# A change to a kernel

A Trainium2 kernel in raw Bass. Each change is traced through the code before it is run; then its result is given, and at the end why.

## The inputs

From the reference program:

~~~python
D_MODEL = 2048
BATCH = 1
SEQ = 256
DEPTH = 1
DEC_BATCH = 8
DEC_SEQ = 4
PAST_LEN = 2048
PAGE_SIZE = 128
D_MIX = D_MODEL
D_MLSTM = D_MIX // 2
N_HEADS = 4
HEAD_DIM = D_MLSTM // N_HEADS
D_CONV = D_MIX - D_MLSTM
CONV_WIDTH = 31
D_FF = 5632
CHUNK = 64
EPS = 1e-6
FFN_RES = 0.5
D_IN = 4 * D_MLSTM + 2 * D_CONV + 2 * N_HEADS
kernel_name = "hymba_mlstm_conformerconv_macaron_step"
_drawn_inputs = setup_inputs
def setup_inputs(seed: int = 0) -> dict:
    key = jax.random.key(seed)
    ks = iter(jax.random.split(key, 40))
    nrm = lambda shape, s: jax.random.normal(next(ks), shape, jnp.float32) * s
    gain = lambda shape: 1.0 + nrm(shape, 0.05)
    Lr = DEPTH
    b_f = jnp.broadcast_to(jnp.linspace(3.0, 6.0, N_HEADS, dtype=jnp.float32), (Lr, N_HEADS)) + nrm((Lr, N_HEADS), 0.01)
    return {
        "x_prompt": nrm((BATCH, SEQ, D_MODEL), 1.0),
        "x_sample": nrm((DEC_BATCH, DEC_SEQ, D_MODEL), 1.0),
        "state_mlstm_C": nrm((Lr, DEC_BATCH, N_HEADS, HEAD_DIM, HEAD_DIM), 0.1),
        "state_mlstm_n": nrm((Lr, DEC_BATCH, N_HEADS, HEAD_DIM), 0.1),
        "state_mlstm_m": nrm((Lr, DEC_BATCH, N_HEADS), 1.0),
        "state_conv": nrm((Lr, DEC_BATCH, CONV_WIDTH - 1, D_CONV), 0.5),
        "g_ffn1_pre": gain((Lr, D_MODEL)),
        "w_ffn1_gate": nrm((Lr, D_MODEL, D_FF), D_MODEL ** -0.5),
        "w_ffn1_up": nrm((Lr, D_MODEL, D_FF), D_MODEL ** -0.5),
        "w_ffn1_down": nrm((Lr, D_FF, D_MODEL), D_FF ** -0.5),
        "g_ffn1_post": gain((Lr, D_MODEL)),
        "g_mix_pre": gain((Lr, D_MODEL)),
        "w_in": nrm((Lr, D_MODEL, D_IN), D_MODEL ** -0.5),
        "b_igate": nrm((Lr, N_HEADS), 0.1),
        "b_fgate": b_f,
        "w_dw": nrm((Lr, CONV_WIDTH, D_CONV), CONV_WIDTH ** -0.5),
        "b_dw": nrm((Lr, D_CONV), 0.02),
        "g_conv_ln": gain((Lr, D_CONV)),
        "b_conv_ln": nrm((Lr, D_CONV), 0.02),
        "w_out": nrm((Lr, D_MIX, D_MODEL), D_MIX ** -0.5),
        "g_mix_post": gain((Lr, D_MODEL)),
        "g_ffn2_pre": gain((Lr, D_MODEL)),
        "w_ffn2_gate": nrm((Lr, D_MODEL, D_FF), D_MODEL ** -0.5),
        "w_ffn2_up": nrm((Lr, D_MODEL, D_FF), D_MODEL ** -0.5),
        "w_ffn2_down": nrm((Lr, D_FF, D_MODEL), D_FF ** -0.5),
        "g_ffn2_post": gain((Lr, D_MODEL)),
    }
def setup_inputs(seed=0):
    import zlib
    import numpy as np
    out = dict(_drawn_inputs(seed))
    spreads = {}
    factors = {'b_dw': 3.473, 'b_conv_ln': 7.614, 'g_ffn2_post': 3.455}
    for name, (base, spread) in spreads.items():
        noise = np.random.default_rng([zlib.crc32(name.encode()), seed]).standard_normal(out[name].shape)
        drawn = base * np.exp(spread * noise) if base else spread * noise
        out[name] = __import__('jax').numpy.asarray(drawn.astype(out[name].dtype))
    for name, factor in factors.items():
        out[name] = (out[name] * factor).astype(out[name].dtype)
    return out
~~~

## The kernel

This version passes the check below. Parts that the changes do not touch are left out, as marked.

~~~python
from contextlib import ExitStack
import concourse.bass as bass
import concourse.mybir as mybir
import numpy as np
F32 = mybir.dt.float32
F32R = mybir.dt.float32r
ALU = mybir.AluOpType
ACT = mybir.ActivationFunctionType
AX_X = mybir.AxisListType.X
P = 128
D_MODEL = 2048
D_FF = 5632
SEQ = 256
NB, NT = 8, 4
NS = NB * NT
TOK = SEQ + NS
H, DH = 4, 256
DC = DH // P
D_MLSTM = H * DH
D_CONV = D_MODEL - D_MLSTM
TAPS = 31
# ... lines 22 to 25 left out
CH = 8
SLOTS = 4
# ... lines 28 to 31 left out
LOOK = 3
# ... lines 33 to 39 left out
LAST_BANK = 5
LATE_BANK = (7, 6, 5, 7)
BLOCKS = (0, P, TOK - P)
FIRST = 5
# ... lines 44 to 47 left out
EARLY_P, EARLY_T = FFN_PIECES, FFN_TILES
HEAD_P, HEAD_T = EARLY_P + XC // CH, EARLY_T + 1
# ... lines 50 to 64 left out
MIX = OUT_P - HEAD_P
CONV_AT = (0, 18, 42, 66)
KEYS_AT = (8, 30, 54, 78)
GATE_O_AT = (26, 50, 74, 90)
EARLY = (1, "a0")
GATE_M = 32
# ... lines 71 to 73 left out
QUERY_AT = ((16, 4), (14, 1), (14, 1), (16, 1))
ATTEND_AT = ((17, 5), (15, 5), (15, 5), (17, 5))
# ... lines 76 to 81 stand in the diff
        for n, kind in enumerate(("a0", "b0", "a1", "b1")):
            if (h, kind) != EARLY:
                kinds[CONV_AT[h] // 2 + n] = (h, kind)
        for n, kind in enumerate(("k0", "k1", "v0", "v1", "q0", "q1")):
            kinds[KEYS_AT[h] // 2 + n] = (h, kind)
        for n, kind in enumerate(("o0", "o1")):
            kinds[GATE_O_AT[h] // 2 + n] = (h, kind)
    return kinds
TILE_KINDS = tile_kinds()
def tile_of(h, kind):
    return EARLY_T if (h, kind) == EARLY else HEAD_T + TILE_KINDS.index((h, kind))
# ... lines 93 to 96 left out
def dve_splits(g, i=None):
    if HEAD_P + MIX_FROM + LOOK <= g < HEAD_P + MIX + 8:
        return g - HEAD_P - LOOK in DVE_LO
    if i is None:
        for begin, n in ((0, 0), (EARLY_P, 4), (FFN2_P, 4)):
            if n <= g - begin <= 18:
                return g - begin not in (12, 13)
    return g % 2 == 0
# ... lines 105 to 108 left out
        self.eng, self.sem, self.base, self.k, self.i, self.per = eng, sem, 0, 0, None, 0
# ... lines 110 to 114 left out
        self.base, self.k, self.i, self.per = self.base + self.k, 0, i, per
    def leave(self, times):
        assert self.k == self.per, (self.k, self.per)
        self.base, self.k, self.i, self.per = self.base + self.per * times, 0, None, 0
def hybrid_layer_kernel(nc, stream, x_in, vecs, gate_w, gate_vec, c_in, n_in, conv_in,
                        y_out, cp_out, np_out, cs_out, ns_out, m_out, conv_out):
    with ExitStack() as ctx:
        def sb(name, shape, dt=F32):
            return ctx.enter_context(nc.sbuf_tensor(name, shape, dt))
        def sem(name):
            return ctx.enter_context(nc.semaphore(name))
# ... lines 126 to 142 left out
        scr = sb("scr", [P, 7, TOK])
        arena = [-(-nc.sbuf_base // 32) * 32]
        pad_bytes = -(-4 * PADT // 32) * 32
        def place(name, shape, dt=F32, where=None):
            t = nc.alloc_sbuf_tensor_at(name, shape, dt, offset=where if where is not None else arena[0])
            if where is None:
                arena[0] += -(-4 * int(np.prod(shape[1:])) // 32) * 32
            return t
# ... lines 151 to 159 stand in the diff
        y_at = arena[0]
        y = place("y", [P, XC, TOK])
# ... lines 162 to 166 left out
        qkvo = place("qkvo", [P, 4, DC, TOK])
        yc = place("yc", [P, CC, TOK])
        c_at = arena[0]
        C = place("C", [P, NB, DC, DH])
        lfb = place("lfb", [H, PADT], F32, c_at)
        lfm = place("lfm", [H, PADT], F32, c_at + pad_bytes)
        igp = place("igp", [H, PADT], F32, c_at + 2 * pad_bytes)
        one = place("one", [H, PADT], F32, c_at + 3 * pad_bytes)
# ... lines 175 to 185 stand in the diff
        qw = place("qw", [P, DC, 2, NS])
        assert arena[0] <= y_end, (arena, y_end)
        arena[0] = y_end
        gt = place("gt", [H, 5, TOK], F32, arena[0])
        vm_at = arena[0]
        gwt_at = vm_at + 4 * 5 * TOK
# ... lines 192 to 198 stand in the diff
        prod_at = arena[0]
        prod = place("prod", [P, NT, NB, TAPS])
# ... lines 201 to 214 left out
        turn = place("turn", [P, 2])
        sel = place("sel", [P, NS + H])
        gv = place("gv", [H, 2 + NB])
        mout = place("mout", [H, 1 + NB])
        assert arena[0] <= nc.sbuf_usable_end, (arena, nc.sbuf_usable_end)
# ... lines 220 to 235 stand in the diff
        x_landed = [sem(f"x_landed{n}") for n in range(len(X_GROUPS))]
        half_landed, half_hi, half_lo = sem("half_landed"), sem("half_hi"), sem("half_lo")
# ... lines 238 to 245 left out
        lo_ready = [sem(f"lo_ready{s}") for s in range(SLOTS)]
# ... lines 247 to 264 left out
        hist_landed, sigb_ready, u_ready = sem("hist_landed"), sem("sigb_ready"), sem("u_ready")
        tap_chain, red_ready, prod_ready = sem("tap_chain"), sem("red_ready"), sem("prod_ready")
# ... lines 267 to 274 stand in the diff
        sc_done, st_ready, num_done, rden_ready, ro_ready = (sem("sc_done"), sem("st_ready"), sem("num_done"),
                                                             sem("rden_ready"), sem("ro_ready"))
# ... lines 277 to 290 left out
        turn_ready, sums_ready = sem("turn_ready"), sem("sums_ready")
        v_turned, v_stored, v_landed = sem("v_turned"), sem("v_stored"), sem("v_landed")
        k_turned, k_stored, late_landed = sem("k_turned"), sem("k_stored"), sem("late_landed")
# ... lines 294 to 322 left out
        def _(sp):
# ... lines 324 to 337 left out
            for s in range(SLOTS):
                x_group(5 + s)
                sp.wait_ge(lo_ready[s], 1)
                sp.dma_start(raw[:, s, :], stream[SLOTS + s]).then_inc(landed[s], 16)
            sp.dma_start(vec[:, XC:VEC], vecs[:, XC:VEC]).then_inc(vec_landed, 16)
            sp.dma_start(gwt[:, :, :], gate_w).then_inc(gates_landed, 16)
            with sp.Fori(2, PIECES // SLOTS) as m:
                for s in range(SLOTS):
                    sp.wait_ge(lo_ready[s], m * 1)
                    sp.dma_start(raw[:, s, :], stream[m * SLOTS + s]).then_inc(landed[s], 16)
            for g in range(PIECES // SLOTS * SLOTS, PIECES):
                sp.wait_ge(lo_ready[g % SLOTS], g // SLOTS)
                sp.dma_start(raw[:, g % SLOTS, :], stream[g]).then_inc(landed[g % SLOTS], 16)
# ... lines 351 to 374 left out
        def _(pe):
# ... lines 376 to 380 left out
            def piece_start(g, per, i):
                pe.wait_ge(lo_ready[g % SLOTS], at(g // SLOTS + 1, per // SLOTS, i))
# ... lines 383 to 400 left out
            def project_first(T, g, x_from):
# ... lines 402 to 424 left out
                for k in range(1, XC):
                    blocks = [(t,) + divmod(FIRST * k + t, CH) for t in range(FIRST)]
                    w = [(g + n) % SLOTS for t, n, j in blocks]
                    cols = [slice(j * P, (j + 1) * P) for t, n, j in blocks]
# ... lines 429 to 451 left out
            def token_sums(src, first, last, rest=0):
                for c, lo in enumerate(BLOCKS):
                    if rest and c == 1:
                        pe.wait_ge(sq_rest, rest)
                    mm = pe.matmul(bank[4][:, c:c + 1], src[:, lo:lo + P], ones[:, 0:1],
# ... lines 457 to 459 left out
            def post_norm(stage, banks):
# ... lines 461 to 469 left out
                for b in banks:
                    for c, lo in enumerate(BLOCKS):
                        mm = pe.transpose(bank[b][:, lo:lo + P], nfac[:, c:c + 1].broadcast_to([P, P]), ident[:, :])
                    mm.then_inc(norm_row, 1)
# ... lines 474 to 518 left out
            def gate_parts():
# ... lines 520 to 523 left out
                for r in range(XC // Q_GROUP):
                    for j in range(Q_GROUP):
                        mm = pe.matmul(bank[7][GATE_M * j:GATE_M * (j + 1), 0:TOK], gwt[:, r * Q_GROUP + j, :],
                                       x[:, r * Q_GROUP + j, :], start=r == 0, stop=r == XC // Q_GROUP - 1,
                                       skip_group_check=True, tile_position=(0, GATE_M * j))
                mm.then_inc(gates_part, 1)
            def gate_sums():
                pe.wait_ge(sel_ready, 2)
                pe.wait_ge(gates_kept, 1)
                pe.matmul(bank[7][0:NS + H, 0:TOK], sel[:, :], scr[:, 4, :], start=True, stop=True).then_inc(gates_done, 1)
            def token_columns():
# ... lines 535 to 538 left out
                for t in range(3):
                    mm = pe.matmul(bank[7][:, 2 * H * t:2 * H * (t + 1)], both[:, t * P:(t + 1) * P], turn8,
                                   start=True, stop=True)
                mm.then_inc(colT_done, 1)
            def scores(h):
                pe.wait_ge(tile_evicted, tile_of(h, "q1") + 1)
                pe.wait_ge(keys4_ready, h + 1)
# ... lines 546 to 554 left out
                for c in range(DC):
                    mm = pe.matmul(bank[7][:, SEQ + P:SEQ + P + NS], keys4[:, c, :], q[:, c, SEQ:TOK],
                                   start=(c == 0), stop=(c == DC - 1))
                mm.then_inc(sc_done, 1)
            def query_memory(h):
# ... lines 560 to 564 left out
                for r in range(NB // Q_GROUP):
                    for c in range(DC):
                        for j in range(Q_GROUP):
                            mm = pe.matmul(bank[4][NS * j:NS * (j + 1), 0:DH], qw[:, c, r, :],
# ... lines 569 to 571 left out
                mm.then_inc(qc_done, 1)
            def denominators(h):
                pe.wait_ge(st_ready, h + 1)
                pe.wait_ge(sums_ready, h + 1)
                out = bank[7]
                pe.matmul(out[:, 0:P], ones[:, :], st[:, 0:P], start=True, stop=False, skip_group_check=True)
# ... lines 578 to 584 stand in the diff
                    pe.wait_ge(mix_ready, 2 * h)
# ... lines 586 to 594 stand in the diff
            def update_memory(h, b):
                if b < 2:
# ... lines 597 to 601 left out
                for c in range(DC):
                    mm = pe.matmul(out[:, c * DH:(c + 1) * DH], k4[:, c * P:(c + 1) * P], vm[:, b, :],
                                   start=True, stop=True)
                mm.then_inc(cu_done, 1)
            def prompt_memory(h):
                pe.wait_ge(late_landed, 32)
                if h == 2:
                    pe.wait_ge(rpost_ready, 3)
                if h == 3:
                    pe.wait_ge(late_copied, 1)
# ... lines 612 to 620 stand in the diff
                pe.matmul(bank[4][:, 0:TOK], ones[:, :], ysum[:, :], start=True, stop=True).then_inc(ln_sum, 1)
            def ln_squares():
# ... lines 623 to 625 left out
            def between(p, j):
                for h in range(H):
                    k = p - KEYS_AT[h]
# ... lines 629 to 723 left out
        def _(act):
            def split_hi(g, per=0, i=None):
                if g >= PIECES:
                    return
                act.wait_ge(landed[g % SLOTS], at(16 * (g // SLOTS + 1), 16 * per // SLOTS, i))
                if g >= SLOTS or i is not None:
                    act.wait_ge(piece_done, at(g - 3, per, i))
                act.activation(whi[:, g % SLOTS, :], raw[:, g % SLOTS, :], ACT.Copy).then_inc(hi_ready, 1)
# ... lines 732 to 741 left out
            def early_operands(pre, post):
                act.activation(scr[:, 0, :], x[:, 0, :], ACT.Copy, scale=gain(pre, 0)).then_inc(old_first, 1)
                act.activation(y[:, 1, :], y[:, 1, :], ACT.Copy, scale=gain(post, 1)).then_inc(y_second, 1)
            def x_operands(g, pre, stage, splits):
                n_new, n_x = (XC - 2) * stage, XC * (stage + 1)
                act.wait_ge(norm_row, 2 * stage + 2)
                act.activation(rpost[:, :], bank[5][:, 0:TOK], ACT.Copy).then_inc(rpost_ready, 1)
                for c in range(1, XC):
# ... lines 750 to 752 left out
                    if c == 1:
                        act.wait_ge(x_ready, n_x + 1)
                        act.activation(x[:, 0, :], bank[6][:, 0:TOK], ACT.Copy).then_inc(x_first, 1)
# ... lines 756 to 759 left out
                    act.activation(xh[:, c, :], x[:, c, :], ACT.Copy, scale=gain(pre, c)).then_inc(x_hi, 1)
# ... lines 761 to 764 left out
            def first_operands():
# ... lines 766 to 768 left out
                def high(c):
                    group = [a <= c < b for a, b in X_GROUPS].index(True)
                    act.wait_ge(x_landed[group], 16)
                    act.activation(xh[:, c, :], x[:, c, :], ACT.Copy, scale=gain("g_ffn1_pre", c)).then_inc(x_hi, 1)
# ... lines 773 to 775 left out
                act.activation(whi[:, 0, 0:FIRST * P], raw[:, 0, 0:FIRST * P], ACT.Copy).then_inc(first_hi, 1)
# ... lines 777 to 780 left out
                act.activation(whi[:, 0, FIRST * P:PIECE], raw[:, 0, FIRST * P:PIECE], ACT.Copy).then_inc(hi_ready, 1)
                act.wait_ge(half_landed, 16)
                act.activation(whi[:, 1, 0:HALF], raw[:, 1, 0:HALF], ACT.Copy).then_inc(half_hi, 1)
                act.wait_ge(landed[1], 16)
                act.activation(whi[:, 1, HALF:PIECE], raw[:, 1, HALF:PIECE], ACT.Copy).then_inc(hi_ready, 1)
# ... lines 786 to 794 left out
            def ffn(g, T, f_from, sq_from, norm_at):
                for half, n in enumerate(FF_HALVES):
                    def gate_up(i, T, f, k, before, after):
# ... lines 798 to 802 left out
                        act.activation(scr[:, 2, :], scr[:, f % 2, :], ACT.Sigmoid).then_inc(sig_ready, 1)
# ... lines 804 to 806 left out
                        act.activation(hh[:, k, :], scr[:, 4, :], ACT.Copy).then_inc(h_hi, 1)
# ... lines 808 to 821 left out
                    T, g = T + 2 * n, g + UP_PIECES[half]
# ... lines 823 to 830 stand in the diff
                    if half == 0:
# ... lines 832 to 838 left out
            def last_squares(src):
                act.activation(sq[:, 1, 0:P], src[:, 0:P], ACT.Square).then_inc(sq_ready, 1)
                act.activation(sq[:, 1, P:TOK], src[:, P:TOK], ACT.Square).then_inc(sq_rest, 1)
            def down_body(g, T, tiles, n, per, i, half, sq_from, d0, norm_at):
                t = 0
                for p in range(per):
                    split_hi(g + p + LOOK, per, i)
                    if (p + 1) * CH >= (t + 1) * n:
                        if half == 1:
# ... lines 848 to 852 left out
                            if c < XC - 1:
                                act.wait_ge(tile_evicted, T + t + 1)
                                src = y[:, c, :]
                            else:
                                act.wait_ge(piece_done, g + per)
                                src = bank[LAST_BANK][:, 0:TOK]
                            act.wait_ge(ssq_added, SQ_BUFS + sq_from + c - 1)
                            if c < XC - 1:
                                act.activation(sq[:, c % 2, :], src, ACT.Square).then_inc(sq_ready, 1)
# ... lines 862 to 866 left out
                            elif c == XC - 1:
                                act.activation(y[:, c, :], src, ACT.Copy).then_inc(tile_evicted, 1)
# ... lines 869 to 876 left out
            def gate_logs():
# ... lines 878 to 880 left out
                act.activation(g_e, g_az, ACT.Exp, scale=-1.0).then_inc(e_ready, 1)
# ... lines 882 to 895 left out
            def conv_part(h, c):
                if h == 0 and c == 9:
                    act.wait_ge(tile_evicted, tile_of(0, "b1") + 1)
                    act.activation(scr[:, 2:4, :], scr[:, 5:7, :], ACT.Sigmoid).then_inc(sigb_ready, 2)
                if h and c in (4, 8):
# ... lines 901 to 903 left out
                    act.activation(scr[:, 2, :], scr[:, 1, :], ACT.Sigmoid).then_inc(sigb_ready, 1)
# ... lines 905 to 907 left out
                    act.dma_start(upad[:, :, DEC_AT:UP_W], conv_in[h]).then_inc(hist_landed, 16)
# ... lines 909 to 918 stand in the diff
            def head_part(h, k):
# ... lines 920 to 930 left out
                if k == 9:
# ... lines 932 to 937 left out
                    act.activation(wt[:, 0:SEQ], bc[:, h % 2, R_BM:R_BM + SEQ], ACT.Exp, bias=col[:, 0, h:h + 1])
                    act.activation(wt[:, SEQ:SEQ + P], bc[:, h % 2, R_BM + P:R_BM + SEQ], ACT.Exp, bias=col[:, 2, h:h + 1])
                    act.wait_ge(cap_added, h + 1)
                    act.activation(wt[:, SEQ + P:SEQ + P + NS], wt[:, SEQ + P:SEQ + P + NS], ACT.Exp,
                                   bias=col[:, 4, h:h + 1]).then_inc(w_exp, 1)
                if k == 8:
                    act.wait_ge(tile_evicted, tile_of(h, "v1") + 1)
                    if h:
                        act.wait_ge(sc_done, h)
# ... lines 947 to 991 stand in the diff
                    act.wait_ge(cu_evicted, NB * (h + 1))
                    act.dma_start(cs_out[h], C[:, :, :, :]).then_inc(cs_stored, 16)
            def gate_part(h, o):
                if o in (2, 4):
# ... lines 996 to 1001 left out
                    act.activation(qkvo[:, 3, e, :], scr[:, 3, :], ACT.Sigmoid).then_inc(osig_ready, 1)
                if o in ((7, 7) if h == H - 1 else (5, 7)):
                    for e in (0, 1) if h == H - 1 else ((o - 5) // 2,):
                        act.wait_ge(hm_ready, 2 * h + e + 1)
                        act.activation(mh[:, h * DC + e, :], bank[5 + e][:, 0:TOK], ACT.Copy).then_inc(hm_hi, 1)
            def ln_part(p):
                if p == MIX - 6:
# ... lines 1009 to 1014 left out
                    act.activation(scr[:, 0, :], yc[:, 7, :], ACT.Square).then_inc(ln_sq, 1)
                if p == MIX - 3:
                    act.wait_ge(ln_var, 1)
                    act.activation(scr[:, 2, :], scr[:, 1, :], ACT.Sqrt).then_inc(ln_sd, 1)
# ... lines 1019 to 1024 left out
                if p in (MIX + 1, MIX + 2):
# ... lines 1026 to 1028 left out
                    act.activation(xh[:, 4 * n:4 * n + 4, :], yc[:, 4 * n:4 * n + 4, :], ACT.Copy).then_inc(ln_hi, 1)
            for p in range(MIX_FROM, MIX + 8):
                split_hi(HEAD_P + p + LOOK)
                if p == MIX_FROM:
                    load_table(2, ACT.Sqrt)
                    act.wait_ge(gates_part, 1)
                    act.activation(scr[:, 4, :], bank[7][:, 0:TOK], ACT.Copy).then_inc(gates_kept, 1)
# ... lines 1036 to 1074 left out
            act.activation(y[:, XC - 1, :], last, ACT.Copy).then_inc(tile_evicted, 1)
# ... lines 1076 to 1078 left out
            act.wait_ge(v_stored, 64 * H)
            act.wait_ge(k_stored, 64 * H)
# ... lines 1081 to 1089 left out
            act.activation(rpost[:, :], bank[5][:, 0:TOK], ACT.Copy).then_inc(rpost_ready, 1)
# ... lines 1091 to 1093 left out
        def _(dve):
            chain = Chain(dve, dve_chain)
            link = chain.link
            def split_lo(g, per=0, i=None):
# ... lines 1098 to 1100 left out
                dve.tensor_tensor(wlo[:, g % SLOTS, :], raw[:, g % SLOTS, :], whi[:, g % SLOTS, :].bitcast(F32),
                                  ALU.subtract).then_inc(lo_ready[g % SLOTS], 1)
# ... lines 1103 to 1196 left out
            def evict_scaled(T, tper, i, out, k=None):
                src = bank[tile_bank(T)][:, 0:TOK]
# ... lines 1199 to 1242 left out
            def down_body(g, T, tiles, n, per, i, half, d0):
                t = 0
                for p in range(per):
                    split_lo(g + p + LOOK, per, i)
                    if (p + 1) * CH >= (t + 1) * n:
# ... lines 1248 to 1254 left out
                        src = bank[(T + t - 1) % 4][:, 0:TOK]
# ... lines 1256 to 1260 left out
            def evict(p):
                h, kind = TILE_KINDS[p // 2 - 1]
                T = HEAD_T + p // 2 - 1
                j = int(kind[1])
                src = bank[tile_bank(T)][:, 0:TOK]
                dve.wait_ge(piece_done, HEAD_P + p)
# ... lines 1267 to 1277 left out
                elif kind[0] == "v":
                    if h:
                        dve.wait_ge(k_stored, 64 * h)
# ... lines 1281 to 1309 left out
            dve.wait_ge(piece_done, HEAD_P + MIX_FROM)
# ... lines 1311 to 1350 left out
            dve.tensor_reduce(ntmp[:, 0, :].rearrange("p (r j) -> p r j", j=Q_GROUP), own, AX_X, ALU.add)
            link(dve.tensor_reduce(turn[:, 1:2], cap[:, :], AX_X, ALU.max))
            dve.tensor_reduce(turn[:, 0:1], ntmp[:, 0, :], AX_X, ALU.add).then_inc(turn_ready, 1)
            dve.tensor_scalar(turn[:, 1:2], turn[:, 1:2], 0.0, None, ALU.is_ge).then_inc(turn_ready, 1)
            def tap(h, j, k):
# ... lines 1356 to 1365 left out
                                                   op0=ALU.mult, op1=ALU.add)
# ... lines 1367 to 1373 stand in the diff
                        dve.wait_ge(red_ready, n)
                    windows = bass.AP(upad, j * UP_W + DEC_AT, [[2 * UP_W, P], [1, NT], [DEC_W, NB], [1, TAPS]])
                    taps = bass.AP(vec, V_TAP + n * TAPS, [[VEC, P], [0, NT], [0, NB], [1, TAPS]])
                    dve.tensor_tensor(prod[:, :, :, :], windows, taps, ALU.mult).then_inc(prod_ready, 1)
                    dve.wait_ge(prod_ready, n + 1)
                    y_dec = yc[:, n, SEQ:TOK].rearrange("p (b t) -> p t b", t=NT)
                    dve.tensor_reduce(y_dec, prod[:, :, :, :], AX_X, ALU.add).then_inc(red_ready, 1)
# ... lines 1381 to 1399 left out
            def head_part(h, k):
                late = LATE[h] > 0
                if k == 7 and h == 0:
                    dve.wait_ge(colT_done, 1)
                    dve.tensor_copy(col[:, :, :].rearrange("p k h -> p (k h)"), bank[7][:, 0:6 * H])\
                       .then_inc(col_ready, 1)
                    dve.wait_ge(col_ready, 1)
                if k == 8:
                    if h == 0:
# ... lines 1409 to 1438 stand in the diff
                    if h:
                        dve.wait_ge(num_done, 3 * h)
                    n, groups = Q_GROUP * NT, NB // Q_GROUP
                    w = bc[:, h % 2, R_WI:R_GK].rearrange("p (r i) -> p r i", r=groups).unsqueeze(1)
                    link(dve.tensor_tensor(bass.AP(qw, 0, [[DC * groups * NS, P], [groups * NS, DC], [NS + n, groups], [1, n]]),
                                           qkvo[:, 0, :, SEQ:TOK].rearrange("p c (r i) -> p c r i", r=groups),
# ... lines 1445 to 1452 left out
                if k == 13:
                    dve.wait_ge(sc_done, h + 1)
                    dve.wait_ge(w_ready, h + 1)
                    if h:
                        dve.wait_ge(num_done, 3 * h)
                        dve.wait_ge(ro_ready, 2 * h)
                    n = SEQ + P
                    dve.tensor_tensor(st[:, 0:n], bank[7][:, 0:n], wt[:, 0:n], ALU.mult)
                    again = bank[5][:, 0:P + NS]
                    link(dve.tensor_tensor(again, bank[7][:, SEQ:n + NS], wt[:, SEQ:n + NS], ALU.mult))
                    dve.tensor_tensor(st[:, n:n + NS].rearrange("p (r j t) -> p r j t", j=Q_GROUP, t=NT),
                                      again[:, P:P + NS].rearrange("p (r j t) -> p r j t", j=Q_GROUP, t=NT),
                                      own, ALU.add).then_inc(st_ready, 1)
                    dve.tensor_tensor(scr[:, 4, P:SEQ], again[:, 0:P], st[:, P:SEQ], ALU.add)
                    dve.tensor_tensor(scr[:, 4, SEQ:TOK], again[:, P:P + NS], qwn[:, 0, :], ALU.add)\
                       .then_inc(sums_ready, 1)
                if k == (16 if late else 15):
                    dve.wait_ge(qc_done, h + 1)
                    dve.wait_ge(turn_ready, 2)
                    dve.scalar_tensor_tensor(out=qct[:, :], in0=bank[4][:, 0:DH], scalar=turn[:, 0:1], in1=vs[:, :],
                                             op0=ALU.mult, op1=ALU.add).then_inc(qc_evicted, 1)
                if k == 14 and h < H - 1:
                    conv_decode(h)
                if k == 15:
                    dve.wait_ge(num_done, 3 * h + 1)
                    den = bank[7][:, 0:TOK]
                    link(dve.scalar_tensor_tensor(out=scr[:, 4, :], in0=den, scalar=-1.0,
                                                  in1=bc[:, h % 2, R_EM:R_EM + TOK], op0=ALU.mult, op1=ALU.max))
                    dve.tensor_tensor(scr[:, 4, :], den, scr[:, 4, :], ALU.max).then_inc(den_ready, 1)
                    dve.wait_ge(den_ready, h + 1)
                    dve.reciprocal(scr[:, 4, :], scr[:, 4, :]).then_inc(rden_ready, 1)
                first = k - 16 - LATE[h]
                for b in ((0, 1, 2), (3, 4), (5, 6, 7))[first] if 0 <= first < 3 else ():
                    dve.wait_ge(cu_done, NB * h + b + 1)
                    src = bank[4 if b % 2 else 7][:, :]
# ... lines 1488 to 1502 left out
            def gate_part(h, o):
                late = h == H - 1
                if o in ((6,) if late else (4, 6)):
                    for e in (0, 1) if late else (o // 2 - 2,):
                        dve.wait_ge(num_done, 3 * h + 3)
                        dve.wait_ge(ro_ready, 2 * h + e + 1)
                        head = bank[5 + e][:, 0:TOK]
                        dve.tensor_tensor(head, head, qkvo[:, 3, e, :], ALU.mult).then_inc(hm_ready, 1)
                if o in ((7,) if late else (6, 8)):
                    for e in (0, 1) if late else (o // 2 - 3,):
                        dve.wait_ge(hm_hi, 2 * h + e + 1)
                        dve.tensor_tensor(ml[:, h * DC + e, :], bank[5 + e][:, 0:TOK],
                                          mh[:, h * DC + e, :].bitcast(F32), ALU.subtract).then_inc(mix_ready, 1)
            def ln_part(p):
# ... lines 1517 to 1530 left out
                if p == MIX - 3:
                    dve.wait_ge(ln_sqsum, 1)
                    dve.wait_ge(sigb_ready, 2 * H)
                    dve.tensor_scalar(scr[:, 1, :], mean, 1.0 / D_CONV, EPS, ALU.mult, ALU.add).then_inc(ln_var, 1)
# ... lines 1535 to 1548 left out
                if p in (MIX + 1, MIX + 2):
                    n = p - MIX - 1
                    dve.wait_ge(ln_hi, n + 1)
                    dve.tensor_tensor(xh[:, CC + 4 * n:CC + 4 * n + 4, :], yc[:, 4 * n:4 * n + 4, :],
                                      xh[:, 4 * n:4 * n + 4, :].bitcast(F32), ALU.subtract).then_inc(conv_ready, 1)
            for p in range(MIX_FROM, MIX + 8):
# ... lines 1555 to 1558 left out
                for h in range(H):
                    head_part(h, p - KEYS_AT[h])
# ... lines 1561 to 1563 left out
                    ln_part(p)
                split_lo(HEAD_P + p + LOOK)
# ... lines 1566 to 1572 stand in the diff
                else:
                    dve.wait_ge(piece_done, OUT_P + 8)
                out_evict(t, None)
            with dve.Fori(1, XC // 4 - 1) as i:
                for p in range(8):
                    split_lo(OUT_P + p + LOOK, 8, i)
# ... lines 1579 to 1581 left out
            for p in range(8):
                split_lo(OUT_P + p + LOOK, 8, XC // 4 - 1)
# ... lines 1584 to 1595 left out
        def _(pool):
            def split_lo(g, per=0, i=None):
# ... lines 1598 to 1600 left out
                pool.tensor_tensor(wlo[:, g % SLOTS, :], raw[:, g % SLOTS, :], whi[:, g % SLOTS, :].bitcast(F32),
                                   ALU.subtract).then_inc(lo_ready[g % SLOTS], 1)
# ... lines 1603 to 1725 left out
            def head_part(h, k):
                if k == 8:
# ... lines 1728 to 1731 left out
                    pool.tensor_tensor(wt[:, SEQ + P:SEQ + P + NS], bc[:, h % 2, R_BM + SEQ:R_BM + TOK], cap[:, :], ALU.add)\
                        .then_inc(cap_added, 1)
                    pool.wait_ge(tile_evicted, tile_of(h, "k1") + 1)
                    if h:
                        pool.wait_ge(nn_ready, h)
                        pool.wait_ge(k_turned, h)
                    for c in range(DC):
                        last = pool.tensor_tensor(scr[:, 5 + c, :], qkvo[:, 1, c, :], bc[:, h % 2, R_GK:R_GK + TOK], ALU.mult)
                    last.then_inc(kg_ready, 1)
                if k == 10:
                    pool.wait_ge(w_exp, h + 1)
# ... lines 1743 to 1748 stand in the diff
                    pool.wait_ge(rden_ready, h + 1)
                    pool.wait_ge(osig_ready, 2 * h + e + 1)
                    pool.tensor_tensor(qkvo[:, 3, e, :], qkvo[:, 3, e, :], scr[:, 4, :], ALU.mult).then_inc(ro_ready, 1)
            for p in range(MIX_FROM, MIX + 8):
                split_lo(HEAD_P + p + LOOK)
# ... lines 1754 to 1759 left out
                for h in range(H):
                    conv_part(h, p - CONV_AT[h])
                    head_part(h, p - KEYS_AT[h])
# ... lines 1763 to 1787 left out
def _pieces(w, order):
    chunks = w.reshape(w.shape[0] // P, P, w.shape[1] // P, P)
    flat = np.array(order).reshape(-1, CH, 2)
# ... lines 1791 to 1806 left out
def kernel(**inputs):
# ... lines 1808 to 1813 left out
    per = D_MLSTM // P
# ... lines 1815 to 1829 left out
    col = lambda v: v.reshape(-1, P).T
# ... lines 1831 to 1863 left out
~~~

## The check

Each version is built for the chip and then run in the instruction-level simulator with its race detector on. The run must end, and the outputs must be finite and agree with the reference within bounds. A version can fail by a data race, a semaphore race, a deadlock, NaN or inf, wrong values, a read of memory that it has not written, or a refusal by the build. The simulator fills memory that was never written with NaN and refuses most reads of bytes that still belong to an earlier tile.

## Change 1, to the kernel above

~~~diff
--- before.py
+++ after.py
@@ -76,6 +76,8 @@
 MIX_FROM = (FIRST - 1) * XC // CH
 DVE_LO = {h + k for h in KEYS_AT[1:3] for k in (12, 13, 14, 20, 21)} | {h + k for h in KEYS_AT[:1] for k in (18, 20)} | {MIX + k for k in (-9, -6, -5, -4, -1, 0, 1, 2, 4)}
 Q_GROUP = 4
+VBLOCKS = DC * SEQ // NS
+DBLOCKS = 2 * DC
 def tile_kinds():
     kinds = [None] * (H * HEAD_TILES - 1)
     for h in range(H):
@@ -151,9 +153,8 @@
         xl_at = arena[0]
         xl = place("xl", [P, XC, TOK], F32R)
         row_copy = nc.dram_tensor("row_copy", [H, ROWS], F32, kind="Internal").ap()
-        turned_v = nc.dram_tensor("turned_v", [SEQ // NS, NS, DC, H, P // NS, NS], F32, kind="Internal").ap()
-        turned_d = nc.dram_tensor("turned_d", [H, NS, 2, DC, P // NS, NS], F32, kind="Internal").ap()
-        turned_k = nc.dram_tensor("turned_k", [SEQ // NS, NS, DC, H, P // NS, NS], F32, kind="Internal").ap()
+        turned_v = nc.dram_tensor("turned_v", [VBLOCKS + DBLOCKS, NS, H, P // NS, NS], F32, kind="Internal").ap()
+        turned_k = nc.dram_tensor("turned_k", [VBLOCKS, NS, H, P // NS, NS], F32, kind="Internal").ap()
         mix_at = arena[0]
         hh = place("hh", [P, FF_HALVES[0], TOK], F32R)
         hl = place("hl", [P, FF_HALVES[0], TOK], F32R)
@@ -175,11 +176,11 @@
         mrun = place("mrun", [H, PADT], F32, c_at + 4 * pad_bytes)
         cpr = place("cpr", [P, DC, DH])
         bc = place("bc", [P, 2, ROWS])
-        vtok = place("vtok", [P, 2, DH])
+        vtok = place("vtok", [P, DC, 2, P])
         k4 = place("k4", [P, DH], F32R)
         v4 = place("v4", [P, DH], F32R)
         vs = place("vs", [P, DH])
-        kraw = place("kraw", [P, DH])
+        dec = place("dec", [P, 2, DH])
         wt = place("wt", [P, SEQ + P + NS])
         st = place("st", [P, SEQ + P + NS])
         col = place("col", [P, 6, H])
@@ -192,7 +193,7 @@
         gwt = place("gwt", [P, XC, GATE_M], F32, gwt_at)
         assert gwt_at + 4 * XC * GATE_M <= vm_at + 4 * NB * DH
         vm = place("vm", [P, NB, DH], F32R)
-        late_kv = place("late_kv", [P, 2, 2, H * DH], F32, xl_at)
+        late_kv = place("late_kv", [P, 2, DC, 2, H * P], F32, xl_at)
         late_c = place("late_c", [P, H, DC, DH], F32, vm_at)
         upad_at = arena[0]
         upad = place("upad", [P, 2, UP_W])
@@ -220,16 +221,15 @@
         rowc, rowg = both[0:H, :], both[NS:NS + H, :]
         def squares(h):
             flat = prod[:, :, :, :].rearrange("p t b k -> p (t b k)") if h < H - 1 else bc[:, 0, :]
-            return flat[:, 0:DC * SEQ].rearrange("p (c s) -> p c s", c=DC)
-        def dec_squares(h):
-            flat = prod[:, :, :, :].rearrange("p t b k -> p (t b k)") if h < H - 1 else bc[:, 0, :]
-            return flat[:, DC * SEQ:DC * (SEQ + 2 * NS)].rearrange("p (n a) -> p n a", a=NS)
-        key_squares = qkvo[:, 2, :, :].rearrange("p c t -> p (c t)")[:, 0:DC * SEQ].rearrange("p (c s) -> p c s", c=DC)
+            return flat[:, 0:(VBLOCKS + DBLOCKS) * NS].rearrange("p (q a) -> p q a", a=NS)
+        key_squares = qkvo[:, 2, :, :].rearrange("p c t -> p (c t)")[:, 0:DC * SEQ].rearrange("p (q a) -> p q a", a=NS)
+        def over(blocks, n):
+            per = SEQ // NS
+            return blocks[:, per * n:per * (n + 1), :].rearrange("p q a -> p (q a)")
         ysum = rpost
         own = bass.AP(ident, 0, [[P, P], [Q_GROUP * NT, NB // Q_GROUP], [NS + NT, Q_GROUP], [1, NT]])
         qct = sq[:, :, :].rearrange("p a t -> p (a t)")[:, 0:DH]
         keys4 = cpr[:, 0, :].rearrange("p (c m) -> p c m", c=DC)
-        vraw = cpr[:, 1, :]
         psum = ctx.enter_context(nc.psum_tensor("bank", [P, 8, 512], F32))
         bank = [psum[:, i, :] for i in range(8)]
         landed = [sem(f"piece_landed{s}") for s in range(SLOTS)]
@@ -267,8 +267,7 @@
         conv_done, ysum_added = sem("conv_done"), sem("ysum_added")
         w_exp, w_ready, wz_ready, mask_ready = sem("w_exp"), sem("w_ready"), sem("wz_ready"), sem("mask_ready")
         dec_hi, dec_lo, vm_ready = sem("dec_hi"), sem("dec_lo"), sem("vm_ready")
-        keys4_ready, d_turned, d_stored, d_landed = (sem("keys4_ready"), sem("d_turned"), sem("d_stored"),
-                                                     sem("d_landed"))
+        keys4_ready, dec_landed, dec_part = sem("keys4_ready"), sem("dec_landed"), sem("dec_part")
         qw_ready, den_ready = sem("qw_ready"), sem("den_ready")
         qc_done, qc_evicted, cu_done, cu_evicted = (sem("qc_done"), sem("qc_evicted"), sem("cu_done"),
                                                     sem("cu_evicted"))
@@ -578,7 +577,7 @@
                 pe.matmul(out[:, P:TOK], ones[:, :], scr[:, 4, P:TOK], start=False, stop=True, skip_group_check=True)\
                     .then_inc(num_done, 1)
             def attend(h):
-                pe.wait_ge(v_landed, 32 * (h + 1))
+                pe.wait_ge(v_landed, 16 * (h + 1))
                 pe.wait_ge(sums_ready, h + 1)
                 pe.wait_ge(qc_evicted, h + 1)
                 if h:
@@ -586,9 +585,9 @@
                 for e in range(DC):
                     out = bank[5 + e]
                     cols = slice(e * P, (e + 1) * P)
-                    pe.matmul(out[:, 0:SEQ], vtok[:, 0, cols], st[:, 0:SEQ], start=True, stop=False,
+                    pe.matmul(out[:, 0:SEQ], vtok[:, e, 0, :], st[:, 0:SEQ], start=True, stop=False,
                               skip_group_check=True)
-                    pe.matmul(out[:, P:SEQ], vtok[:, 1, cols], st[:, SEQ:SEQ + P], start=False, stop=True,
+                    pe.matmul(out[:, P:SEQ], vtok[:, e, 1, :], st[:, SEQ:SEQ + P], start=False, stop=True,
                               skip_group_check=True)
                     pe.matmul(out[:, SEQ:TOK], qct[:, cols], st[:, SEQ + P:SEQ + P + NS], start=False, stop=True,
                               skip_group_check=True).then_inc(num_done, 1)
@@ -612,9 +611,9 @@
                 out = bank[LATE_BANK[h]]
                 for c in range(DC):
                     for t in range(2):
-                        v = late_kv[:, 0, t, :].rearrange("p (c h e) -> p c h e", c=DC, h=H)[:, :, h, :]
-                        mm = pe.matmul(out[:, c * DH:(c + 1) * DH], late_kv[:, 1, t, (c * H + h) * P:(c * H + h + 1) * P],
-                                       v, start=(t == 0), stop=(t == 1))
+                        own = slice(h * P, (h + 1) * P)
+                        mm = pe.matmul(out[:, c * DH:(c + 1) * DH], late_kv[:, 1, c, t, own], late_kv[:, 0, :, t, own],
+                                       start=(t == 0), stop=(t == 1))
                 mm.then_inc(late_done, 1)
             def ln_mean():
                 pe.wait_ge(ysum_added, 2 * H)
@@ -823,8 +822,8 @@
                     if half == 1 and norm_at == 4:
                         act.wait_ge(piece_done, g)
                         for m, a in enumerate((turned_v, turned_k)):
-                            rows_of = a.rearrange("j b c h i a -> (j b) (c h i a)").rearrange("(p t) e -> p t e", p=P)
-                            act.dma_start(late_kv[:, m, :, :], rows_of).then_inc(late_landed, 16)
+                            act.dma_start(late_kv[:, m, :, :, :].rearrange("p c t e -> p (c t) e"),
+                                          by_token(a[0:VBLOCKS]).rearrange("p n h i a -> p n (h i a)")).then_inc(late_landed, 16)
                     tiles = 4 if half == 0 else 8
                     per = tiles * n // CH
                     loops = XC // tiles
@@ -909,10 +908,11 @@
                 if c == (14 if h == 0 else 11):
                     act.wait_ge(u_ready, 2 * h + 2)
                     act.dma_start(conv_out[h], upad[:, :, SEQ:UP_W]).then_inc(conv_stored, 16)
+            def by_token(blocks):
+                return blocks.rearrange("(n j) b h i a -> (j b) n h i a", j=P // NS)
             def store_squares(a, h, src, stored):
                 for i in range(P // NS):
-                    act.dma_start(a[:, :, :, h, i, :].rearrange("j b c a -> b c j a"),
-                                  src[NS * i:NS * (i + 1), :, :].rearrange("b c (j a) -> b c j a", a=NS))\
+                    act.dma_start(a[:, :, h, i, :].rearrange("q b a -> b q a"), src[NS * i:NS * (i + 1), :, :])\
                        .then_inc(stored, 16)
             def spread_rows(h):
                 act.dma_start(bc[:, h % 2, :], row_copy[h:h + 1, :].broadcast_to([P, ROWS])).then_inc(bc_landed[h % 2], 16)
@@ -947,45 +947,38 @@
                     act.activation(keys4.rearrange("p c (j t) -> p c j t", j=P // NS), four(qkvo[:, 1, :, SEQ:TOK]),
                                    ACT.Copy).then_inc(keys4_ready, 1)
                 if k == 9:
-                    act.wait_ge(d_turned, h + 1)
-                    for i in range(P // NS):
-                        act.dma_start(turned_d[h][:, :, :, i, :].rearrange("b n c a -> b (n c) a"),
-                                      dec_squares(h)[NS * i:NS * (i + 1), :, :]).then_inc(d_stored, 16)
-                if k == 10:
                     act.wait_ge(v_turned, h + 1)
                     store_squares(turned_v, h, squares(h), v_stored)
                 if k == 11:
-                    act.wait_ge(d_stored, 64 * (h + 1))
+                    act.wait_ge(v_stored, 64 * (h + 1))
                     if h:
                         act.wait_ge(dec_lo, h)
+                        act.wait_ge(num_done, 3 * h)
                     for j in range(P // NS):
-                        for n, t in enumerate((vraw, kraw)):
-                            act.dma_start(t[NS * j:NS * (j + 1), :], turned_d[h][:, n, :, :, :].rearrange("b c i a -> b (c i a)"))\
-                               .then_inc(d_landed, 16)
-                if k == 12:
-                    act.wait_ge(v_stored, 64 * (h + 1))
-                    if h:
-                        act.wait_ge(num_done, 3 * h)
-                    for t in range(2):
-                        half = turned_v[4 * t:4 * t + 4, :, :, h, :, :].rearrange("j b c i a -> (j b) c (i a)")
-                        act.dma_start(vtok[:, t, :].rearrange("p (c e) -> p c e", c=DC), half).then_inc(v_landed, 16)
-                if k == 19:
-                    act.wait_ge(k_turned, h + 1)
-                    store_squares(turned_k, h, key_squares, k_stored)
-                if k == 12:
-                    act.wait_ge(d_landed, 128 * (h + 1))
+                        rows_of = turned_v[VBLOCKS:VBLOCKS + DBLOCKS, :, h, :, :].rearrange("q b i a -> b q (i a)")
+                        act.dma_start(dec[NS * j:NS * (j + 1), :, :].rearrange("p n (c e) -> p (n c) e", c=DC), rows_of)\
+                           .then_inc(dec_landed, 16)
+                    act.dma_start(vtok[:, :, :, :].rearrange("p c t e -> p (c t) e"),
+                                  by_token(turned_v[0:VBLOCKS])[:, :, h, :, :].rearrange("p n i a -> p n (i a)"))\
+                       .then_inc(v_landed, 16)
+                if k == 13:
+                    act.wait_ge(dec_landed, 64 * (h + 1))
                     act.wait_ge(col_ready, 1)
                     act.wait_ge(turn_ready, 2)
                     if h:
                         act.wait_ge(cu_done, NB * h)
                         act.wait_ge(qc_evicted, h)
-                    act.activation(vs[:, :], vraw, ACT.Copy, scale=turn[:, 1:2])
-                    act.activation(v4[:, :], vraw, ACT.Copy, scale=col[:, 5, h:h + 1])
-                    act.activation(k4[:, :], kraw[:, :], ACT.Copy).then_inc(dec_hi, 1)
-                if k in (13, 14):
+                    act.activation(vs[:, :], dec[:, 0, :], ACT.Copy, scale=turn[:, 1:2])
+                    act.activation(v4[:, :], dec[:, 0, :], ACT.Copy, scale=col[:, 5, h:h + 1])
+                    act.activation(k4[:, :], dec[:, 1, :], ACT.Copy).then_inc(dec_hi, 1)
+                    act.activation(dec[:, 0, :], dec[:, 0, :], ACT.Copy, scale=col[:, 5, h:h + 1]).then_inc(dec_hi, 1)
+                if k == 19:
+                    act.wait_ge(k_turned, h + 1)
+                    store_squares(turned_k, h, key_squares, k_stored)
+                if k in (14, 15):
                     act.wait_ge(dec_lo, h + 1)
                     act.wait_ge(mask_ready, 1)
-                    for b in range(4 * (k - 13), 4 * (k - 12)):
+                    for b in range(4 * (k - 14), 4 * (k - 13)):
                         act.activation(vm[:, b, :], v4[:, :].bitcast(F32), ACT.Copy, scale=mask[:, b:b + 1])\
                            .then_inc(vm_ready, 1)
                 if k == 20 + LATE[h]:
@@ -1367,7 +1360,6 @@
                 ins.then_inc(tap_chain, 1)
             def conv_decode(h):
                 dve.wait_ge(v_stored, 64 * min(h + 1, H - 1))
-                dve.wait_ge(d_stored, 64 * min(h + 1, H - 1))
                 for j in range(2):
                     n = 2 * h + j
                     if n:
@@ -1409,30 +1401,19 @@
                         dve.wait_ge(rows_stored, 32)
                     else:
                         dve.wait_ge(v_stored, 64 * h)
-                        dve.wait_ge(d_stored, 64 * h)
                     dve.wait_ge(tile_evicted, tile_of(h, "v1") + 1)
                     for c in range(DC):
-                        last = dve.transpose(out=squares(h)[:, c, :], in_=qkvo[:, 2, c, 0:SEQ])
-                    last.then_inc(v_turned, 1)
+                        dve.transpose(out=over(squares(h), c), in_=qkvo[:, 2, c, 0:SEQ])
                     for n in range(2):
                         for c in range(DC):
-                            last = dve.transpose(out=dec_squares(h)[:, DC * n + c, :], in_=qkvo[:, 2 - n, c, SEQ:TOK])
-                    last.then_inc(d_turned, 1)
+                            last = dve.transpose(out=squares(h)[:, VBLOCKS + DC * n + c, :], in_=qkvo[:, 2 - n, c, SEQ:TOK])
+                    last.then_inc(v_turned, 1)
                 if k == 18:
                     dve.wait_ge(kg_ready, h + 1)
-                    dve.wait_ge(d_turned, h + 1)
+                    dve.wait_ge(v_turned, h + 1)
                     for c in range(DC):
-                        last = dve.transpose(out=key_squares[:, c, :], in_=scr[:, 5 + c, 0:SEQ])
+                        last = dve.transpose(out=over(key_squares, c), in_=scr[:, 5 + c, 0:SEQ])
                     last.then_inc(k_turned, 1)
-                if k == 13:
-                    dve.wait_ge(dec_hi, h + 1)
-                    for r in (NS, 3 * NS):
-                        dve.scalar_tensor_tensor(out=v4[r:r + NS, :], in0=vraw[r:r + NS, :],
-                                                 scalar=col[r:r + NS, 5, h:h + 1], in1=v4[r:r + NS, :].bitcast(F32),
-                                                 op0=ALU.mult, op1=ALU.subtract)
-                    half = slice(2 * NS, P)
-                    dve.tensor_tensor(k4[half, :], kraw[half, :], k4[half, :].bitcast(F32), ALU.subtract)\
-                       .then_inc(dec_lo, 1)
                 if k == 12:
                     dve.wait_ge(tile_evicted, tile_of(h, "q1") + 1)
                     dve.wait_ge(bc_landed[h % 2], 16 * (h // 2 + 1))
@@ -1566,7 +1547,6 @@
             def out_evict(t, i):
                 dve.tensor_copy(y[:, at(t, 4, i), :], bank[(OUT_T + t) % 4][:, 0:TOK]).then_inc(tile_evicted, 1)
             dve.wait_ge(v_stored, 64 * H)
-            dve.wait_ge(d_stored, 64 * H)
             for t in range(4):
                 if t < 3:
                     dve.wait_ge(out0_done, t + 1)
@@ -1743,6 +1723,21 @@
                     diag = wt[:, 0:2 * SEQ - P].rearrange("p (k l) -> p k l", l=P)[:, 0:3:2, :]
                     pool.affine_select(out=diag, in_=diag, compare_op=ALU.is_ge, fill=0.0, base=0,
                                        pattern=[[0, 2], [1, P]], channel_multiplier=-1).then_inc(w_ready, 1)
+                if k == 13:
+                    g = HEAD_P + KEYS_AT[h] + k + LOOK
+                    while dve_splits(g):
+                        g -= 1
+                    pool.wait_ge(lo_ready[g % SLOTS], g // SLOTS + 1)
+                    pool.wait_ge(w_ready, h + 1)
+                    pool.wait_ge(dec_hi, 2 * (h + 1))
+                    for n, r in enumerate((NS, 3 * NS)):
+                        pool.tensor_tensor(v4[r:r + NS, :], dec[r:r + NS, 0, :], v4[r:r + NS, :].bitcast(F32), ALU.subtract)\
+                            .then_inc(dec_part, 1)
+                        pool.wait_ge(dec_part, 2 * h + n + 1)
+                    half = slice(2 * NS, P)
+                    pool.tensor_tensor(k4[half, :], dec[half, 1, :], k4[half, :].bitcast(F32), ALU.subtract)\
+                        .then_inc(dec_lo, 1)
+                    pool.wait_ge(dec_lo, h + 1)
             def gate_part(h, o):
                 if o in (3, 5):
                     e = (o - 3) // 2
~~~

### Trace

1. The diff, in order.
   - Constants: `VBLOCKS` = 2·256/32 = 16, `DBLOCKS` = 4.
   - DRAM: `turned_v` becomes [20,32,4,4,32], `turned_k` [16,32,4,4,32]; `turned_d` goes.
   - SBUF: `vtok` is reshaped at equal size, `kraw` becomes `dec` [P,2,256] (+1 KiB), `late_kv` is reshaped.
   - Views: `squares` and `key_squares` become block views, `over` is new, `vraw` goes.
   - Semaphores: `d_*` go; `dec_landed` and `dec_part` come.
   - PE: `attend` waits `v_landed` 16(h+1) and slices `vtok` anew; `prompt_memory` slices `late_kv` anew.
   - ACT: late loads, `by_token`, `store_squares`, k = 9, 11, 13, 14, 15.
   - DVE: the `d_stored` waits and the k==13 residual block go; transposes are renamed.
   - Pool: new k==13 residual block.

2. Layout of v. `over(squares(h), c)` covers blocks 8c..8c+7, 256 contiguous columns, so block q = 8c+j holds tokens 32j..32j+31. `store_squares` writes `turned_v[q,b,h,i,a]` from partition 32i+b, giving channel 128c+32i+a of token 32j+b. `by_token` splits q as (n j) with j of 4, so n = 2c+t and partition = 32j+b. Strides are q 16384 and b 512; (j b) merges since 32·512 = 16384. For q = 0, 5, 15, n = 0, 1, 3 and j = 0, 1, 3. The destination `p c t e -> p (c t) e` has the same n. Layout agrees.

3. The decode blocks. Blocks 16+2n+c come from `qkvo[:, 2 - n, c, SEQ:TOK]`, so n=0 is v and n=1 is k. `rows_of` is [32,4,128], and the destination `(n c) e` is [32,4,128] on each of four quadrants. `dec[:,0]` is v and `dec[:,1]` is k. The highest block is 19, so 640 columns are used. `prod` has 992; `bc[:, 0, :]` held 2·(256+64) = 640 before as well.

4. Late memory. Each `late_kv` half is [P,4,512] and `rearrange("p n h i a -> p n (h i a)")` is [128,4,512]. The stationary operand `late_kv[:, 1, c, t, own]` is 128 columns and the moving `late_kv[:, 0, :, t, own]` is 2×128 = 256. `own` is assigned only inside `prompt_memory`, so the outer mask that DVE uses is untouched. Late loads keep 2·16 = 32 counts. `by_token` is a local of the ACT body, resolved at call time; the `norm_at == 4` call must follow the stores it reads.

5. Counts. `v_stored` gets four DMAs per head, 64, and both the `dec` and `vtok` loads follow that wait. `dec_landed` gets 4·16 = 64 per head, matching 64(h+1). `v_landed` gets 16 per head. For `vtok` overwrite, `num_done` rises by three per head (one from denominators, two from attend), so 3h is right. Is the last load of `dec` protected? `dec_lo` ≥ h comes after Pool's last read and after `dec_hi` 2h, so ACT's and Pool's reads are both behind it.

6. ACT at k==13. `vs`, `v4` read `dec[:,0]`; `k4` reads `dec[:,1]`; the fourth rescales `dec[:,0]` in place. The in-place write only follows earlier reads of the same engine, with no wait between them. Two increments of `dec_hi` per head match `dec_hi, 2 * (h + 1)`. Pool's `dec - v4` is then v·w minus the rounded v·w, as DVE formed it.

7. Pool at k==13. Operands are all SBUF, quadrant starts 32, 96, and 64 with 64 rows: legal, no PSUM. Is the `lo_ready` wait satisfiable? For h=1, p=43 and g = HEAD_P+46; p=43 and 42 are in `DVE_LO`, 41 is not, so g falls to HEAD_P+44, already issued by Pool. For h=0, p=21 is not in it, so g = HEAD_P+24. The wait is on earlier Pool work, hence no cycle. Does `dec_hi` need Pool? ACT needs `dec_landed`, `col_ready`, `turn_ready`, and for h>0 older `cu_done` and `qc_evicted`; none needs this head's later splits. Each residual waits on the last.

8. `v4` and `k4` reuse: ACT waits `dec_lo` before `vm`, and `cu_done` NB·h before rewriting. `vm_ready` moves one k later, to 14 and 15. ACT's `split_hi` at p waits on PE only for pieces before p, so PE inside piece p cannot block it. No deadlock shows.

9. Transposed scratch. The removed `d_stored` waits are absorbed by `v_stored`, which now covers decode blocks too; `v_turned` is attached to the very last transpose. DVE k==18 still waits for it before overwriting `qkvo[:, 2]`.

10. What went with the removed DVE block: `dve.wait_ge(dec_hi, h + 1)`. It also ordered ACT's write of `vs` before DVE's `in1=vs[:, :]` at k==15 or 16, where the printed waits are only `qc_done` and `turn_ready`. Is there another edge? ACT issues `split_hi` at the start of each p, so the split at k=14 follows the k=13 copies in ACT order; a DVE split consuming that piece inherits them.
    - For h=1 and 2, k=14 is in `DVE_LO` (p=44, 68), and `split_lo` at the end of that p precedes k=15. Closed.
    - For h=3, `kinds` has 47 entries at two pieces each, so MIX is presumably 94 and MIX-1 = 93 is k=15; with the late slot, k=16, that split precedes the read.
    - For h=0, p=22 and 23 are not in `DVE_LO` (26 and 28 are), so no split helps.

11. Head 0 further. `evict(24)` handles a1 of head 1 (indices 9..12 map to p = 20, 22, 24, 26). Its target must first be freed, and ACT makes the sigmoid of head 1's b0 in `conv_part` at c=4, p=22, after p=21's copies. A wait there on `u_ready` or `sigb_ready` for a count that includes that sigmoid or its product would order `vs` before a k==16 read at p=24. Those evict lines and `LATE` are left out, as are the waits of `query_memory`. The printed lines therefore show no definite unordered access, but do not close this one.

12. Space. `dec` adds 1024 bytes below `y_end`; the omitted sizes prevent a total, and an assert guards it.

13. Weighing. Layout, counts and wait cycles agree. The riskiest access is the DVE read of `vs`, closed for heads 1 and 2 by `split_lo(HEAD_P + p + LOOK)` and, given the late slot, for head 3; head 0 rests on the reuse of the convolution scratch. The forecast is a pass, with a data race on `vs` as the main alternative.

Verdict before the run: it passes the check (chance of passing: 64 in 100).

### Result

The version failed with a data race.

~~~text
RaceCondition: Single-core race (core 0)
READ(vs_68) without proper synchronization with prior op WRITE(vs_68) which is Activation instruction #507, but this READ is only synchronized with Activation instructions through #506.
Prior Instruction I-9536 : ACT Activation wait:S[turn_ready]>=2 out=[dt.float32@vs_68_set:[[256, 128], [1, 256]]] in=[dt.float32@dec_69_set:[[512, 128], [1, 256]], 0, dt.float32@turn_93_set+1:[[2, 128], [1, 1]], 0] func=ActivationFunctionType.Copy 
Current Instruction I-11678 : DVE TensorScalarPtr wait:S[turn_ready]>=2 out=[dt.float32@sq_set:[[576, 128], [1, 256]]] in=[dt.float32@bank_set+2048:[[4096, 128], [1, 256]], dt.float32@turn_93_set:[[2, 128], [1, 1]], dt.float32@vs_68_set:[[256, 128], [1, 256]]] op0=AluOpType.mult reverse0=False op1=AluOpType.add reverse1=False apply_transpose=False is_tensor_scalar_addr=False is_scalar_tensor_tensor=True is_tensor_tensor_scan=False negate_second_output=False  update:S[qc_evicted]++1
~~~

## Trying a fix

Step 10 found it: ACT #507 writes `vs`, DVE I-11678 reads it, synchronized only through ACT #506. ACT's own `turn_ready` wait marks head 0, step 11's open case. Waiting for `dec_hi` at the read covers every head without relying on split order.

~~~diff
--- before.py
+++ after.py
@@ -1450,4 +1450,5 @@
                 if k == (16 if late else 15):
                     dve.wait_ge(qc_done, h + 1)
+                    dve.wait_ge(dec_hi, 2 * (h + 1))
                     dve.wait_ge(turn_ready, 2)
                     dve.scalar_tensor_tensor(out=qct[:, :], in0=bank[4][:, 0:DH], scalar=turn[:, 0:1], in1=vs[:, :],
~~~

Both counted `dec_hi` increments follow ACT's write of `vs`, so the read is ordered for each head. The next head raises `dec_hi` only after `qc_evicted`, so the count cannot run ahead. ACT's k==13 block needs only this head's stored blocks and older memory work, so no cycle appears. No space changes. The remaining risk is another ordering that the removed DVE wait or DVE's former `dec_lo` increment supplied to a left-out line. Chance of passing: 79 in 100.

The patched version passed the check.

The pass confirms that the added wait ends the reported race and that no fault the check can see lay behind it; the patched version was not run on a chip. It cures the fault and keeps the whole change. The wait counts one increment of `dec_hi` more than the read of `vs` needs, that of the in-place rescale of `dec`. The forecast's "needs only" is false: ACT's block also waits for `col_ready` and `turn_ready`, both DVE's and raised earlier.

## Why change 1 failed

The rule comes from the Trainium skill's architecture overview: engines run in parallel, and unsynchronized access to one memory is a real hazard. Before the change, `dve.wait_ge(dec_hi, h + 1)` protected the pair: `k4` carried the increment, and ACT issues it after `vs`. Neither wait left at the read vouches for that copy. A chip could give DVE stale `vs` and so a wrong `qct`; not run.

The trace in hindsight. Step 10 found the removed wait, the write and the read, and wrote that for head 0 "no split helps". Step 11 then looked for rescue in a chain through the convolution scratch, whose DVE wait it could not quote, and step 13 let that chain carry the forecast: "head 0 rests on the reuse of the convolution scratch". The assumption was that a side effect of other work would order the pair. What is printed favoured a race: of the two waits at the read, `turn_ready` is DVE's own count and `qc_done` is PE's. An open access whose only explicit wait had been deleted deserved a forecast of a data race.

Step 11's list of indices for head 1 is also loose: index 9 of `kinds` is head 0's `q1`, since `EARLY` removes head 1's `a0`; only 10 to 12 belong to head 1's convolution. Its p = 24 for `a1` is right.

The trace's other closings are not contradicted: the patched version, differing by one wait, passed.

To carry over. When work moves from one engine to another, list each wait that leaves the old engine and find every later read there that relied on it, including reads of other buffers written before the same increment. If neither the read's remaining waits nor another edge that can be quoted covers the writer, forecast a race.
